# A change to a kernel

A Trainium2 kernel in raw Bass. Each change is traced through the code before it is run; then its result is given, and at the end why.

## The inputs

From the reference program:

~~~python
D_MODEL = 1024
BATCH = 1
SEQ = 256
DEPTH = 1
MEM_LEN = 256
EPS = 1e-6
SSD_HEADS = 16
SSD_HEAD_DIM = 64
SSD_WIDTH = SSD_HEADS * SSD_HEAD_DIM
SSD_GROUPS = 4
SSD_STATE = 128
CONV_WIDTH = 4
SSD_CHUNK = 128
CONV_CH = SSD_WIDTH + 2 * SSD_GROUPS * SSD_STATE
DA_HEADS = 8
DA_HEAD_DIM = 64
DA_V_DIM = 2 * DA_HEAD_DIM
DA_WIDTH = DA_HEADS * DA_V_DIM
Q_BLOCK = 128
NUM_BUCKETS = 32
MAX_DISTANCE = 128
IN_SIZES = (SSD_WIDTH, CONV_CH, SSD_HEADS, DA_WIDTH, DA_WIDTH, DA_WIDTH)
IN_WIDTH = SSD_WIDTH + CONV_CH + SSD_HEADS + 3 * DA_WIDTH
MIX_WIDTH = SSD_WIDTH + DA_WIDTH
CROSS_HEADS = 4
CROSS_HEAD_DIM = D_MODEL // CROSS_HEADS
D_FF = 2816
DEPTH_2 = 2
N_MIXERS = 4
N_MEM = 256
NEG = -1e30
D_FF_2 = ((8 * D_MODEL // 3 + 255) // 256) * 256
POOL_WINDOWS = (2, 4, 8, 16)
POOL_GROUP = D_MODEL // len(POOL_WINDOWS)
NSA_HEADS = 16
NSA_KV_HEADS = 4
NSA_HEAD_DIM = D_MODEL // NSA_HEADS
NSA_CMP_BLOCK = 32
NSA_CMP_STRIDE = 16
NSA_SEL_BLOCK = 64
NSA_N_SELECT = 16
def setup_inputs(seed=0):
    out = dict(first_inputs(seed))
    for name, value in second_inputs(seed + 1).items():
        if name != "x":
            out[name + "_2"] = value
    return out
def setup_inputs(seed=0):
    import zlib
    import numpy as np
    out = dict(_drawn_inputs(seed))
    spreads = {}
    factors = {'norm_ffn1_w': 4.556,
     'conv_b': 6.933,
     'd_skip': 6.235,
     'ssd_norm_w': 4.716,
     'lambda_k1': 3.31,
     'lambda_k2': 2.981,
     'subln_w': 6.307,
     'norm_cross_w': 8.0,
     'norm_mem_w': 8.0,
     'norm_ffn2_w': 8.0,
     'ffn1_norm_2': 5.314,
     'mix_norm_2': 3.936,
     'xattn_norm_2': 8.0,
     'mem_norm_2': 8.0,
     'ffn2_norm_2': 6.51,
     'pool_b_2': 3.233,
     'nsa_cmp_pos_2': 2.759,
     'final_norm_2': 2.806}
    for name, (base, spread) in spreads.items():
        noise = np.random.default_rng([zlib.crc32(name.encode()), seed]).standard_normal(out[name].shape)
        drawn = base * np.exp(spread * noise) if base else spread * noise
        out[name] = __import__('jax').numpy.asarray(drawn.astype(out[name].dtype))
    for name, factor in factors.items():
        out[name] = (out[name] * factor).astype(out[name].dtype)
    return out
~~~

## The kernel

This version passes the check below. Parts that the changes do not touch are left out, as marked.

~~~python
from contextlib import ExitStack
import math
import numpy as np
import concourse.bass as bass
from concourse import mybir
F32 = mybir.dt.float32
F32R = mybir.dt.float32r
BF16 = mybir.dt.bfloat16
ALU = mybir.AluOpType
ACT = mybir.ActivationFunctionType
AX_X = mybir.AxisListType.X
P = 128
S = 256
# ... lines 14 to 43 left out
DOUBLE = 4
COLS = {}
def _cols():
    at = 0
# ... lines 48 to 56 left out
K_IDENT, K_TRIU, K_SEGMASK, K_CAUSAL, K_CMPMASK, K_ANYVIS, K_ONES, K_LATER, K_PAIR, K_INVCNT, NCONST = 0, 128, 256, 384, 640, 672, 674, 802, 930, 932, 996
# ... lines 58 to 73 left out
class Position:
    def __init__(self):
# ... lines 76 to 80 left out
        self.stat = 0
# ... lines 82 to 89 left out
def program(nc, weights, cols, consts, rows, dtw, w2c, relb, onehot, x_in, mems, out, toep):
# ... lines 91 to 93 left out
    with ctx:
        def sb(name, shape, dt=F32):
            return ctx.enter_context(nc.sbuf_tensor(name, shape, dt))
        def sem(name):
            return ctx.enter_context(nc.semaphore(name))
        raw = sb("raw", [P, RAW, 2048])
        w_hi = sb("w_hi", [P, SPL, 2048], F32R)
        w_lo = sb("w_lo", [P, SPL, 2048], F32R)
        x = sb("x", [P, KC, S])
        xT = sb("xT", [P, KC, 2, S], F32R)
        xT_hi, xT_lo = xT[:, :, 0, :], xT[:, :, 1, :]
        mT_hi = sb("mT_hi", [P, KC, S], F32R)
        mT_lo = sb("mT_lo", [P, KC, S], F32R)
# ... lines 107 to 120 stand in the diff
        minus_half = sb("minus_half", [P, 16])
        small = sb("small", [P, 512])
        dtw_hi = sb("dtw_hi", [P, KC, 64], F32R)
        dtw_lo = sb("dtw_lo", [P, KC, 64], F32R)
        arena = sb("arena", [P, ARENA])
        PS = ctx.enter_context(nc.psum_tensor("PS", [P, 8, 512], F32))
        def area(at, *shape):
# ... lines 128 to 139 left out
        rcol, var, var2 = (stat[:, i:i + 2] for i in (0, 4, 6))
        r1, r2 = stat[:, 8:10], stat[:, 10:12]
        mcols, mvar = stat[:, 12:16], stat[:, 16:20]
# ... lines 143 to 147 left out
        ident = con[:, K_IDENT:K_IDENT + P]
# ... lines 149 to 170 left out
        def heads(v, n, w):
            return v.unsqueeze(2).broadcast_to([P, n, w])
# ... lines 173 to 195 left out
        xlo_ready = sem("xlo_ready")
        mhi_ready = sem("mhi_ready")
        mlo_ready = sem("mlo_ready")
        sq_ready = sem("sq_ready")
        sq2_ready = sem("sq2_ready")
        pool_step = sem("pool_step")
        acc_ready = sem("acc_ready")
# ... lines 203 to 209 stand in the diff
        scaled = sem("scaled")
        normed = sem("normed")
        bank_free = [sem(f"bank_free{i}") for i in range(4)]
        gain_ready = sem("gain_ready")
        msq_ready = sem("msq_ready")
        macc_ready = sem("macc_ready")
# ... lines 216 to 222 stand in the diff
        x_logits = sem("x_logits")
        x_max = sem("x_max")
        x_exp = sem("x_exp")
        x_prob = sem("x_prob")
        x_turned = sem("x_turned")
        x_probT = sem("x_probT")
        x_pv = sem("x_pv")
# ... lines 230 to 244 left out
        up_side = sem("up_side")
        gate_taken = sem("gate_taken")
        up_taken = sem("up_taken")
# ... lines 248 to 251 left out
        hlo_ready = sem("hlo_ready")
# ... lines 253 to 341 left out
        def _(sp):
# ... lines 343 to 346 left out
            sp.dma_start(con[:], consts).then_inc(setup, 16)
# ... lines 348 to 363 left out
        def _(pool):
# ... lines 365 to 373 left out
            def chain(instruction):
                steps[0] += 1
                instruction.then_inc(pool_step, 1)
                pool.wait_ge(pool_step, steps[0])
# ... lines 378 to 385 left out
            def statistic(dst, double=False, chunks=KC):
                n = at.stat
                for c in range(1, chunks):
                    pool.wait_ge(sq_ready, KC * n + c + 1)
                    last = pool.tensor_tensor(acc[:, 0, :], sq[:, 0, :] if c == 1 else acc[:, 0, :], sq[:, c, :], ALU.add)
                    if c < chunks - 1 or double:
                        chain(last)
                for c in range(1, KC if double else 1):
                    pool.wait_ge(sq2_ready, c + 1)
                    last = pool.tensor_tensor(acc[:, 1, :], sq2[:, 0, :] if c == 1 else acc[:, 1, :], sq2[:, c, :], ALU.add)
# ... lines 396 to 399 left out
                if not double:
# ... lines 401 to 408 left out
                at.stat += 1
            def memory_statistics():
# ... lines 411 to 413 left out
                for i in range(2):
# ... lines 415 to 418 left out
                    pool.tensor_tensor(acc[:, i, :], v[:, 0, :], v[:, 1, :], ALU.add).then_inc(macc_ready, 1)
                pool.wait_ge(mvar_ready, 1)
                pool.tensor_tensor(mcols, mvar, minus_half[:, 0:4], ALU.pow).then_inc(mcol_ready, 1)
# ... lines 422 to 424 left out
            for i, stage in enumerate(STAGES):
# ... lines 426 to 434 left out
                if stage == "mixer":
# ... lines 436 to 438 left out
                    pool.wait_ge(rrow_ready, at.stat)
                    pool.dma_start(both[:], bass.AP(tensor=toep.tensor, offset=0, ap=[[1, P], [384, 4], [1, S]])
# ... lines 441 to 444 left out
                    pool.dma_start(area(A_BIAS, 4, S),
                                   bass.AP(tensor=toep.tensor, offset=4 * 384, ap=[[1, P], [384, 4], [1, S]])
# ... lines 447 to 460 left out
        def _(pe):
            at = Position()
            def mm3(out, lh, ll, rh, rl, start, stop):
                pe.matmul(out, lh, rh, start=start, stop=False, skip_group_check=True)
                pe.matmul(out, lh, rl, start=False, stop=False, skip_group_check=True)
                return pe.matmul(out, ll, rh, start=False, stop=stop, skip_group_check=True)
# ... lines 467 to 479 left out
            def statistic_sums(double=False, bank=0):
                pe.wait_ge(acc_ready, at.stat + 1)
                for j in range(4 if double else 2):
                    last = pe.matmul(PS[:, bank, j:j + 1], acc[:, j // 2, (j % 2) * P:(j % 2 + 1) * P],
                                     con[:, K_ONES:K_ONES + 1], start=True, stop=True, skip_group_check=True)
                last.then_inc(sum_done, 1)
            def square_sums(bank):
                for c in (5, 6, None, 7):
                    if c is None:
                        pe.wait_ge(acc_ready, at.stat + 1)
                    else:
                        pe.wait_ge(sq_ready, KC * at.stat + c + 1)
                    v = acc[:, 0, :] if c is None else sq[:, c, :]
                    for j in range(2):
# ... lines 494 to 505 stand in the diff
                split_done = xlo_ready if src == "x" else mlo_ready
                pe.wait_ge(lo_ready, n + 1)
                for part, first in ((0, 0), (0, 4), (1, 0), (1, 4)) if fresh is None else ((0, 0), (1, 0), (0, 4), (1, 4)):
                    for k in range(first, first + 4):
                        if fresh is not None and part == 0:
                            pe.wait_ge(split_done, fresh * KC + k + 1)
# ... lines 512 to 540 left out
            def ffn():
                n0, f0 = at.tile, at.ffn
                double = at.norm - 1 == DOUBLE
                def down(n, slot, p, i, start, stop):
                    pe.wait_ge(hlo_ready, f0 + i + 1)
                    accumulate(n, slot, h_hi[:, p], h_lo[:, p], start, stop)
                deferred = double or f0 == 0
                def paired(n, slot, bank, fresh=None, mid=None, halves=False, mid_at=(0, 4)):
                    if halves and fresh is not None:
                        for first in (0, 4):
                            pe.wait_ge(lo_ready if first else first_lo, n + 1)
                            for part in range(2):
                                for k in range(first, first + 4):
                                    pe.wait_ge(xhi_ready, k + 1)
                                    w = k * 256 + part * P
                                    pe.matmul(PS[:, bank + part, 0:S], w_hi[:, slot, w:w + P], xT_hi[:, k, :],
                                              start=k == 0, stop=False, skip_group_check=True)
                                    pe.matmul(PS[:, bank + part, 0:S], w_lo[:, slot, w:w + P], xT_hi[:, k, :],
                                              start=False, stop=k == KC - 1, skip_group_check=True)
                            for part in range(2):
                                for k in range(first, first + 4):
                                    pe.wait_ge(xlo_ready, k + 1)
                                    w = k * 256 + part * P
                                    last = pe.matmul(PS[:, bank + part, S:2 * S], w_hi[:, slot, w:w + P], xT_lo[:, k, :],
                                                     start=False, stop=k == KC - 1, skip_group_check=True)
# ... lines 566 to 569 left out
                    for part, first in ((0, 0), (0, 4), (1, 0), (1, 4)) if fresh is None else ((0, 0), (1, 0), (0, 4), (1, 4)):
                        for k in range(first, first + 4):
# ... lines 572 to 576 left out
                            pe.matmul(PS[:, bank + part, :], w_hi[:, slot, w:w + P],
                                      xT[:, k].rearrange("p a b -> p (a b)"), start=k == 0, stop=False,
                                      skip_group_check=True)
                            last = pe.matmul(PS[:, bank + part, 0:S], w_lo[:, slot, w:w + P], xT_hi[:, k, :],
                                             start=False, stop=k == KC - 1, skip_group_check=True)
# ... lines 582 to 584 left out
                paired(n0, n0 % SPL, 4, at.norm - 1, halves=f0 == 0)
                if deferred:
                    paired(n0 + 1, (n0 + 1) % SPL, 6, halves=f0 == 0)
                    if f0 == 0:
# ... lines 589 to 594 left out
                def pair(it, s, mid=None, first=False, row_inside=False):
                    n = it * 6 + (n0 + 2 + 3 * s)
                    p = (1 + s) % 2
                    pe.wait_ge(gate_taken, it * 2 + (f0 + s + 1))
                    inside = ((lambda: statistic_sums(True)) if double else statistic_row) if row_inside else None
# ... lines 600 to 602 left out
                    pe.wait_ge(up_taken, it * 2 + (f0 + s + 1))
                    inside = (lambda: statistic_row(True)) if row_inside and double else None
                    paired(n + 1, (n0 + 3) % SPL, 6, None, inside, mid_at=(0, 0))
                    if first:
                        pe.wait_ge(rrow_ready, at.stat)
# ... lines 608 to 610 left out
                for a, b in ((1, 2), (2, 4)) if f0 == 0 else ((1, 5),):
                    with pe.Fori(a, b) as it:
                        for s in range(2):
                            pair(it, s)
                if f0 == 0:
                    pe.wait_ge(macc_ready, 2)
                    pe.wait_ge(up_taken, f0 + 9)
                    for j in range(4):
                        last = pe.matmul(PS[:, 7, j:j + 1], acc[:, j // 2, (j % 2) * P:(j % 2 + 1) * P],
                                         con[:, K_ONES:K_ONES + 1], start=True, stop=True, skip_group_check=True)
# ... lines 621 to 632 stand in the diff
                    pe.wait_ge(mrow_ready, 1)
                at.tile += T_FFN
                at.ffn += FI
            def cross():
                q, k, v = area(A_Q, KC, S), area(A_K, KC, S), area(A_V, TT, D)
                s, wT = area(A_XS2, 2, TT, S), area(A_XWT, 2, TT, S)
                p0, h0 = at.proj, at.head
# ... lines 640 to 644 left out
                def logits(h, b):
                    evacuated(f"q{h}")
                    evacuated(f"k{h}")
                    for t in range(TT):
                        for c in range(2):
                            last = pe.matmul(PS[:, b, t * S:(t + 1) * S], q[:, 2 * h + c, t * P:(t + 1) * P],
                                             k[:, 2 * h + c, :], start=c == 0, stop=c == 1, skip_group_check=True)
                    last.then_inc(x_logits, 1)
                def turn_probs(h, b):
                    pe.wait_ge(x_prob, h0 + h + 1)
                    for t in range(TT):
                        for m in range(TT):
                            last = pe.transpose(PS[:, b, m * S + t * P:m * S + (t + 1) * P],
                                                s[:, h % 2, t, m * P:(m + 1) * P], ident)
                    last.then_inc(x_turned, 1)
                def weigh(h, b):
                    evacuated(f"v{h}")
                    pe.wait_ge(x_probT, h0 + h + 1)
                    for c in range(2):
                        at0 = h * X_DIM + c * P
                        for m in range(TT):
                            last = pe.matmul(PS[:, b, c * S:(c + 1) * S], v[:, m, at0:at0 + P], wT[:, h % 2, m, :],
                                             start=m == 0, stop=m == 1, skip_group_check=True)
# ... lines 668 to 677 left out
                pe.wait_ge(rrow_ready, at.stat)
# ... lines 679 to 714 left out
            def pool_cross():
# ... lines 716 to 735 left out
                def logits(h, b):
                    evacuated(f"q{h}")
                    evacuated(f"k{h}")
                    for t in range(TT):
                        for c in range(2):
                            last = pe.matmul(PS[:, b, t * S:(t + 1) * S], q[:, 2 * h + c, t * P:(t + 1) * P],
                                             k[:, 2 * h + c, :], start=c == 0, stop=c == 1, skip_group_check=True)
                    last.then_inc(x_logits, 1)
                def turn_probs(h, b):
                    pe.wait_ge(x_prob, h0 + h + 1)
                    for t in range(TT):
                        for m in range(TT):
                            last = pe.transpose(PS[:, b, m * S + t * P:m * S + (t + 1) * P],
                                                s[:, h % 2, t, m * P:(m + 1) * P], ident)
                    last.then_inc(x_turned, 1)
                def weigh(h, b):
                    evacuated(f"v{h}")
                    pe.wait_ge(x_probT, h0 + h + 1)
                    for c in range(2):
                        at0 = h * X_DIM + c * P
                        for m in range(TT):
                            last = pe.matmul(PS[:, b, c * S:(c + 1) * S], v[:, m, at0:at0 + P], wT[:, h % 2, m, :],
                                             start=m == 0, stop=m == 1, skip_group_check=True)
# ... lines 759 to 766 left out
                pe.wait_ge(rrow_ready, at.stat)
# ... lines 768 to 777 left out
                pe.wait_ge(rrow_ready, at.stat)
# ... lines 779 to 811 left out
            def mixer():
# ... lines 813 to 816 left out
                def turn_xs(j):
# ... lines 818 to 821 left out
                    for m in range(TT):
                        for c in range(2):
                            last = pe.transpose(PS[:, j % 2, m * 256 + c * P:m * 256 + (c + 1) * P],
                                                xsT[:, j % 2, c, m * P:(m + 1) * P], ident)
                    last.then_inc(xs_turned, 1)
                def segment(i):
                    if i >= 2:
                        pe.wait_ge(y_taken, i - 1)
                    pe.matmul(PS[:, i % 2, :], ident16[:], mask16[:].unsqueeze(1).broadcast_to([P, 4, P]),
                              start=True, stop=False, skip_group_check=True)
                    pe.wait_ge(lb_ready, i + 1)
                    pe.matmul(PS[:, i % 2, :], con[:, K_LATER:K_LATER + P], lb[:, i % 2].rearrange("p a b -> p (a b)"),
                              start=False, stop=True, skip_group_check=True).then_inc(seg_done, 1)
                def couple(i):
# ... lines 836 to 838 left out
                    pe.matmul(PS[:, 2 + m, 0:P], bT[:, g, m * P:(m + 1) * P], cT[:, g, m * P:(m + 1) * P],
                              start=True, stop=True, skip_group_check=True).then_inc(cb_done, 1)
                def scan(i):
                    g, m = i // 2, i % 2
                    pe.wait_ge(m_ready, i + 1)
                    for r in range(4):
                        h = 4 * g + r
                        last = pe.matmul(PS[:, m, r * 64:(r + 1) * 64], seg[:, m, r, :],
                                         xdt[:, m, h * 64:(h + 1) * 64], start=True, stop=True, skip_group_check=True)
                    if m == 1:
                        last = pe.matmul(PS[:, m, 256:512], cT[:, g, P:2 * P], prevT[:, g, :],
                                         start=True, stop=True, skip_group_check=True)
                    last.then_inc(y_done, 1)
                def turn_y(g, b):
                    pe.wait_ge(y_scaled, g + 1)
                    for c in range(2):
                        for m in range(TT):
                            last = pe.transpose(PS[:, b, c * 256 + m * P:c * 256 + (m + 1) * P],
                                                xn[:, m, (2 * g + c) * P:(2 * g + c + 1) * P], ident)
                    last.then_inc(y_turned, 1)
                def logits(h, b):
# ... lines 860 to 865 left out
                    for c in range(2):
                        f = slice(64 * c, 64 * c + 64)
                        pe.matmul(PS[:, b + c, 0:P], q[f, e, 0:P], k[f, e, 0:P], start=True, stop=True,
                                  skip_group_check=True)
                        last = pe.matmul(PS[:, b + c, P:3 * P], q[f, e, P:2 * P], k[f, e, :], start=True, stop=True,
                                         skip_group_check=True)
                    last.then_inc(logits_done, 1)
                def turn_probs(h, b):
# ... lines 874 to 876 left out
                    for k in range(3):
                        last = pe.transpose(PS[:, b, k * P:(k + 1) * P], ds[:, h % 2, 0, k * P:(k + 1) * P], ident)
                    last.then_inc(prob_turned, 1)
                def weigh(h, b, taken_o=None):
# ... lines 881 to 888 left out
                    pe.matmul(PS[:, b, P:2 * P], w[:, P:2 * P], v[:, 0, f], start=True, stop=False,
                              skip_group_check=True)
                    pe.matmul(PS[:, b, P:2 * P], w[:, 2 * P:3 * P], v[:, 1, f], start=False, stop=True,
                              skip_group_check=True).then_inc(pv_done, 1)
# ... lines 893 to 909 left out
                pe.wait_ge(rrow_ready, at.stat)
# ... lines 911 to 929 left out
                pe.matmul(PS[:, 3, 64:80], ones, la[:, 0:16], start=True, stop=True,
                          skip_group_check=True).then_inc(lc_done, 1)
# ... lines 932 to 1035 left out
            def nsa():
# ... lines 1037 to 1068 left out
                pe.wait_ge(rrow_ready, at.stat)
# ... lines 1070 to 1124 left out
                def logits(i):
# ... lines 1126 to 1129 left out
                    for a in range(2):
                        o = PS[:, 2 - 2 * (i % 2) + a, :].rearrange("p (b s) -> p b s", b=2)
                        pe.matmul(o[:, :, 0:nk], q[64 * a:64 * a + 64, c, t * P:(t + 1) * P],
                                  kk[64 * a:64 * a + 64, c // 2, :, 0:nk], start=True, stop=False,
                                  skip_group_check=True)
                    for a in range(2):
                        o = PS[:, 2 - 2 * (i % 2) + a, :].rearrange("p (b s) -> p b s", b=2)
                        last = pe.matmul(o[:, :, t * P:(t + 1) * P], ident16[:],
                                         mask16[:].unsqueeze(1).broadcast_to([P, 2, P]), start=False, stop=True,
                                         skip_group_check=True)
# ... lines 1140 to 1215 left out
        def _(act):
# ... lines 1217 to 1274 left out
            def statistic_row(dst, double=False, bank=1):
                act.wait_ge(row_done, at.stat + 1)
# ... lines 1277 to 1282 left out
            def ffn():
                n0, f0 = at.tile, at.ffn
                def silu(p, i):
                    act.wait_ge(silu_in, f0 + i + 1)
                    g = gate[:, p].rearrange("p a b -> p (a b)")
                    act.activation(g, g, ACT.Silu).then_inc(silu_done, 1)
                def hidden_hi(p, i):
                    act.wait_ge(hidden, f0 + i + 1)
# ... lines 1291 to 1302 left out
                double = at.norm - 1 == DOUBLE
# ... lines 1304 to 1341 left out
                if f0 == 0:
                    for s in range(2):
                        pair(4, s)
                    act.wait_ge(mrow_done, 1)
# ... lines 1346 to 1349 left out
            def evacuate(out, func=ACT.Copy, scale=rcol, split_next=True):
                act.wait_ge(rcol_ready, at.stat)
# ... lines 1352 to 1701 left out
            def nsa():
# ... lines 1703 to 1712 left out
                def gelu(i):
                    act.wait_ge(hid_turned, i + 1)
                    for c in range(2):
# ... lines 1716 to 1718 left out
                        else:
                            o = area(A_HIDC + 128 + c * 256, NSA_KV, 4, 16)[:, :, :, 0:NCMP]
                            v = v.unsqueeze(2).broadcast_to([P, NSA_KV, 4, NCMP])
# ... lines 1722 to 1756 left out
                for a in range(2):
                    last = act.activation(vbd[:, :, 64 * a:64 * a + 64],
                                          PS[:, 2, 0:128].rearrange("p (u d) -> p u d", u=2), ACT.Copy,
                                          scale=con[:, K_PAIR + a:K_PAIR + a + 1])
# ... lines 1761 to 1821 left out
        def _(dve):
            at = Position()
            steps = [0]
            def chain(instruction):
                steps[0] += 1
                instruction.then_inc(dve_step, 1)
                dve.wait_ge(dve_step, steps[0])
            def split(n, slot, raw_slot):
                dve.wait_ge(hi_ready, n + 1)
                dve.tensor_tensor(w_lo[:, slot, :], raw[:, raw_slot, :], w_hi[:, slot, :],
                                  ALU.subtract).then_inc(lo_ready, 1)
# ... lines 1833 to 1846 left out
            def low_part(c, src, name, hi, lo, hi_done, lo_done, n):
                dve.wait_ge(hi_done, KC * n + c + 1)
                dve.scalar_tensor_tensor(lo[:, c, :], src[:, c, :], column(name, c), hi[:, c, :],
                                         ALU.mult, ALU.subtract).then_inc(lo_done, 1)
            def first_presplit():
                dve.wait_ge(first_hi, 1)
                dve.tensor_tensor(w_lo[:, 0, 0:1024], raw[:, 0, 0:1024], w_hi[:, 0, 0:1024],
                                  ALU.subtract).then_inc(first_lo, 1)
                dve.wait_ge(setup_gain, 16)
                dve.wait_ge(setup_x, 16)
                for c in range(KC):
                    low_part(c, x, "ffn0", xT_hi, xT_lo, xhi_ready, xlo_ready, 0)
                    if c == 3:
                        dve.wait_ge(hi_ready, 1)
                        dve.wait_ge(first_lo, 1)
                        dve.tensor_tensor(w_lo[:, 0, 1024:2048], raw[:, 0, 1024:2048], w_hi[:, 0, 1024:2048],
                                          ALU.subtract).then_inc(lo_ready, 1)
                dve.wait_ge(first_hi, 2)
                dve.tensor_tensor(w_lo[:, 1, 0:1024], raw[:, 1, 0:1024], w_hi[:, 1, 0:1024],
                                  ALU.subtract).then_inc(first_lo, 1)
                dve.wait_ge(hi_ready, 2)
                dve.wait_ge(first_lo, 2)
                dve.tensor_tensor(w_lo[:, 1, 1024:2048], raw[:, 1, 1024:2048], w_hi[:, 1, 1024:2048],
                                  ALU.subtract).then_inc(lo_ready, 1)
                for n in range(2, SPL):
                    split(n, n, n)
# ... lines 1873 to 1878 stand in the diff
                dve.wait_ge(gain_ready, 1)
                at.norm += 1
                at.split += 1
            def presplit(add, pooled=False, split_last=True, keep=0):
                k = at.norm
                split_too = GAINS[k] != "fnorm"
                for c in range(KC + 2):
# ... lines 1886 to 1906 left out
            def statistic(dst, double=False, bank=0, between=None):
                n = at.stat
                dve.wait_ge(sum_done, n + 1)
                if double:
                    dve.tensor_scalar(var2, PS[:, 0, 2:4], 1.0 / D, None, ALU.mult)
                dve.tensor_scalar(var, PS[:, bank, 0:2], 1.0 / D, EPS, ALU.mult, ALU.add).then_inc(var_ready, 1)
                if between is not None:
                    between()
# ... lines 1915 to 1923 stand in the diff
                b = at.proj % 4
                src = PS[:, 4 + b, :].rearrange("p (a b) -> p a b", a=2)
                for t in range(TT):
                    w = slice(t * P, (t + 1) * P)
                    last = dve.tensor_tensor(out[:, :, w][:, :, ::-1], src[:, :, w],
                                             row[:, w].unsqueeze(1).broadcast_to([P, 2, P]), ALU.mult)
                last.then_inc(bank_free[b], 1)
# ... lines 1931 to 1933 left out
            def evacuate(out, row, factor=None, split_next=True):
# ... lines 1935 to 1937 left out
                row2 = row.unsqueeze(1).broadcast_to([P, 2, S])
# ... lines 1939 to 1950 left out
            def ffn():
                n0, f0 = at.tile, at.ffn
                row2 = rrow[:].unsqueeze(1).broadcast_to([P, 2, S])
                def gate_sum(p, i):
                    dve.wait_ge(gate_side, f0 + i + 1)
                    dve.tensor_tensor(gate[:, p], gate[:, p], PS[:, 4:6, 0:S], ALU.add).then_inc(gate_taken, 1)
                def scaled_gate(p, i, add=True):
                    if add:
                        gate_sum(p, i)
                    dve.wait_ge(gate_taken, f0 + i + 1)
                    dve.tensor_tensor(gate[:, p], gate[:, p], row2, ALU.mult).then_inc(silu_in, 1)
                def up_sum(p, i):
                    dve.wait_ge(up_side, f0 + i + 1)
                    dve.tensor_tensor(hid[:, p], hid[:, p], PS[:, 6:8, 0:S], ALU.add).then_inc(up_taken, 1)
                def product(p, i, add=True):
                    if add:
                        up_sum(p, i)
                    dve.wait_ge(up_taken, f0 + i + 1)
                    dve.tensor_tensor(hid[:, p], hid[:, p], row2, ALU.mult).then_inc(up_scaled, 1)
                    dve.wait_ge(up_scaled, f0 + i + 1)
                    dve.wait_ge(silu_done, f0 + i + 1)
                    dve.tensor_tensor(hid[:, p], hid[:, p], gate[:, p], ALU.mult).then_inc(hidden, 1)
                def hidden_lo(p, i):
                    dve.wait_ge(hhi_ready, f0 + i + 1)
                    dve.tensor_tensor(h_lo[:, p], hid[:, p], h_hi[:, p], ALU.subtract).then_inc(hlo_ready, 1)
                double = at.norm - 1 == DOUBLE
                if double:
                    gate_sum(0, 0)
                    up_sum(0, 0)
                    dve.wait_ge(acc_ready, at.stat + 1)
# ... lines 1981 to 1983 left out
                elif f0 == 0:
# ... lines 1985 to 1991 left out
                if not double:
                    up_sum(0, 0)
                dve.wait_ge(rrow_ready, at.stat)
                scaled_gate(0, 0, False)
                product(0, 0, False)
                if not double:
                    next_split()
                hidden_lo(0, 0)
                def normed_residual(c0):
                    if double:
                        for c in range(c0, c0 + 2):
                            dve.scalar_tensor_tensor(x[:, c, :], x[:, c, :], column("bnorm", c), acc[:, 1, :],
# ... lines 2004 to 2018 left out
                for a, b in ((0, 2), (2, 4)) if f0 == 0 else ((0, 4),):
                    with dve.Fori(a, b) as it:
                        for s in range(2):
                            pair(it, s)
                if f0 == 0:
                    dve.wait_ge(msum_done, 1)
# ... lines 2025 to 2035 stand in the diff
                normed_residual(4)
                pair(4, 1, True)
                normed_residual(6)
                at.tile = n0 + T_FFN
                late[0] = 2
                at.ffn += FI
            def mixer():
# ... lines 2043 to 2057 left out
                def take_xs(j):
# ... lines 2059 to 2063 left out
                    dve.tensor_tensor(xdt[:, :, f].rearrange("p m (a b) -> p m a b", a=4), src,
                                      dt4.unsqueeze(3).broadcast_to([P, TT, 4, 64]), ALU.mult)
                    dve.tensor_tensor(xn[:, :, f].rearrange("p m (a b) -> p m a b", a=4), src,
                                      skip.unsqueeze(1).unsqueeze(3).broadcast_to([P, TT, 4, 64]),
                                      ALU.mult).then_inc(xs_taken, 1)
                def spread(i):
# ... lines 2070 to 2073 left out
                    dve.tensor_tensor(lb[:, m], con[:, K_TRIU:K_TRIU + P].unsqueeze(1).broadcast_to([P, 4, P]),
                                      heads(la[:, h:h + 4], 4, P), ALU.mult).then_inc(lb_ready, 1)
                def coupled(i):
                    dve.wait_ge(cb_done, i + 1)
                    dve.wait_ge(e_ready, i + 1)
                    dve.tensor_tensor(seg[:, i % 2], seg[:, i % 2],
                                      PS[:, 2 + i % 2, 0:P].unsqueeze(1).broadcast_to([P, 4, P]),
                                      ALU.mult).then_inc(m_ready, 1)
                def take_y(i):
# ... lines 2083 to 2086 left out
                    if m == 1:
                        last = dve.tensor_tensor(y_tmp.rearrange("p (a b) -> p a b", a=4),
                                                 PS[:, m, 256:512].rearrange("p (a b) -> p a b", a=4),
                                                 heads(from_start[:, 4 * g:4 * g + 4], 4, 64), ALU.mult)
# ... lines 2091 to 2095 left out
                def y_low(g, b):
                    for c in range(2 * g, 2 * g + 2):
                        dve.wait_ge(y_hi, 2 * g + 2)
                        dve.scalar_tensor_tensor(mT_lo[:, c, :], PS[:, b, (c % 2) * S:(c % 2 + 1) * S],
                                                 column("ssd_norm", c), mT_hi[:, c, :], ALU.mult, ALU.subtract
                                                 ).then_inc(y_lo, 1)
                def biased(h, b):
                    p = h % 2
                    table = both if h < 4 else area(A_BIAS, 4, S)
# ... lines 2105 to 2108 left out
                    for t in range(TT):
                        nk, at0 = (t + 1) * P, t * P
                        bias = table[:, h % 4, (1 - t) * P:(1 - t) * P + nk]
                        last = dve.scalar_tensor_tensor(ds[:, p, :, at0:at0 + nk], PS[:, b:b + 2, at0:at0 + nk],
                                                        DA_DIM ** -0.5, bias.unsqueeze(1).broadcast_to([P, 2, nk]),
# ... lines 2114 to 2119 left out
                def combine(h):
# ... lines 2121 to 2127 left out
                    chain(dve.tensor_tensor(second, second, neg_lam.broadcast_to([P, 2]), ALU.mult))
# ... lines 2129 to 2133 left out
                def o_low(h, b):
                    dve.wait_ge(o_hi, h + 1)
                    src = PS[:, b, 256:512].rearrange("p (m i) -> p m i", m=TT)
                    dve.scalar_tensor_tensor(o_parts(h, h_lo, mT_lo), src[:, :, ::-1], subln2, o_parts(h, h_hi, mT_hi),
                                             ALU.mult, ALU.subtract).then_inc(o_lo, 1)
                def prepared():
# ... lines 2140 to 2145 left out
                    dve.tensor_copy(ident16[:], ident).then_inc(n_masks, 1)
                    dve.tensor_copy(mask16[:], con[:, K_SEGMASK:K_SEGMASK + P]).then_inc(n_masks, 1)
# ... lines 2148 to 2151 left out
                dve.wait_ge(rrow_ready, at.stat)
# ... lines 2153 to 2166 left out
                dve.tensor_scalar(dt_v, dt_u, 1.0, None, ALU.subtract).then_inc(dt_step, 1)
                dve.wait_ge(dt_step, 3)
                chain(dve.tensor_tensor(dt_v, dt_e, dt_v, ALU.subtract))
# ... lines 2170 to 2174 left out
                dve.scalar_tensor_tensor(la.rearrange("p (a b) -> p a b", a=2), dt_v.rearrange("p (a b) -> p a b", a=2),
                                         -1.0, a_exp.unsqueeze(1).broadcast_to([P, 2, 16]),
                                         ALU.mult, ALU.mult).then_inc(la_ready, 1)
                chain(dve.tensor_tensor(neg_lam, lam_e[:, 1:2], lam_e[:, 0:1], ALU.subtract))
# ... lines 2179 to 2187 left out
                dve.tensor_tensor(to_end, PS[:, 3, 64:80], lc[:, 0:16], ALU.subtract).then_inc(lc_ready, 1)
# ... lines 2189 to 2208 left out
                dve.tensor_tensor(area(A_XDTE, 16, 64), xdt[:, 0, :].rearrange("p (a b) -> p a b", a=16),
                                  heads(to_end, 16, 64), ALU.mult).then_inc(xdt_ready, 1)
# ... lines 2211 to 2289 left out
            def pool_cross():
# ... lines 2291 to 2311 left out
                def probability(h):
# ... lines 2313 to 2315 left out
                    dve.tensor_tensor(s[:, p], s[:, p], heads(rsum[:, p, 0:2], 2, S), ALU.mult).then_inc(x_prob, 1)
                def result_lo(h, b):
                    dve.wait_ge(x_ohi, h0 + h + 1)
                    dve.tensor_tensor(h_lo[:, h % 2].rearrange("p a b -> p (a b)"), PS[:, b, :],
                                      h_hi[:, h % 2].rearrange("p a b -> p (a b)"), ALU.subtract).then_inc(x_olo, 1)
# ... lines 2321 to 2328 left out
                dve.wait_ge(rrow_ready, at.stat)
# ... lines 2330 to 2350 left out
                dve.wait_ge(rrow_ready, at.stat)
# ... lines 2352 to 2390 left out
            def nsa():
# ... lines 2392 to 2403 left out
                def block_lo(i):
                    hi, lo = blk_parts(i)
                    dve.wait_ge(blk_hi, i + 1)
                    dve.tensor_tensor(lo, area(A_BLK, 2, 960)[:, i, :], hi, ALU.subtract).then_inc(blk_ready, 1)
                def prepared():
                    dve.tensor_copy(mask16[:], con[:, K_CAUSAL + P:K_CAUSAL + 2 * P]).then_inc(n_masks, 1)
# ... lines 2410 to 2413 left out
                dve.wait_ge(rrow_ready, at.stat)
# ... lines 2415 to 2444 left out
                dve.tensor_tensor(rows16, rows16, heads(cmp_max, 32, 16), ALU.subtract).then_inc(cmp_shifted, 1)
# ... lines 2446 to 2449 left out
                both = cmp_sum.rearrange("p (a b) -> p a b", a=2)
                chain(dve.tensor_tensor(both, both, gt[:, :, 0:48:3], ALU.mult))
                dve.tensor_tensor(rows16, rows16, heads(cmp_sum, 32, 16), ALU.mult).then_inc(cmp_prob, 1)
# ... lines 2453 to 2456 left out
                def probability(j):
# ... lines 2458 to 2465 left out
                    dve.tensor_tensor(v, v, heads(n_rate[:, p, :], 4, nk), ALU.mult).then_inc(n_prob, 1)
# ... lines 2467 to 2478 left out
                for i in range(2, n + 3):
# ... lines 2480 to 2491 left out
                    if i >= 4 and i % 2 == 0:
                        c = (i - 4) // 2
                        dve.wait_ge(n_ohi, c + 1)
                        dve.tensor_tensor(mT_lo[:, c, :], PS[:, 4 + c % 2, 0:S], mT_hi[:, c, :],
                                          ALU.subtract).then_inc(n_olo, 1)
# ... lines 2497 to 2501 left out
            def cross():
# ... lines 2503 to 2513 left out
                def probability(h):
# ... lines 2515 to 2517 left out
                    dve.tensor_tensor(s[:, p], s[:, p], heads(rsum[:, p, 0:2], 2, S), ALU.mult).then_inc(x_prob, 1)
                def result_lo(h, b):
                    dve.wait_ge(x_ohi, h0 + h + 1)
                    dve.tensor_tensor(h_lo[:, h % 2].rearrange("p a b -> p (a b)"), PS[:, b, :],
                                      h_hi[:, h % 2].rearrange("p a b -> p (a b)"), ALU.subtract).then_inc(x_olo, 1)
# ... lines 2523 to 2525 left out
                dve.wait_ge(rrow_ready, at.stat)
# ... lines 2527 to 2561 left out
            for i, stage in enumerate(STAGES):
# ... lines 2563 to 2577 left out
                elif stage == "finalnorm":
                    statistic(rcol, bank=4)
                    dve.wait_ge(row_done, at.stat)
                    for c in range(0, KC, 2):
                        dve.wait_ge(scaled, c + 2)
                        dve.tensor_tensor(x[:, c:c + 2, :], x[:, c:c + 2, :],
                                          PS[:, 5, 0:S].unsqueeze(1).broadcast_to([P, 2, S]), ALU.mult).then_inc(normed, 1)
# ... lines 2585 to 2600 left out
def _constants():
    con = np.zeros((P, NCONST), np.float32)
# ... lines 2603 to 2630 left out
def kernel(**inp):
# ... lines 2632 to 2643 left out
    for stage in STAGES:
# ... lines 2645 to 2647 left out
        elif stage == "cross":
            k, v, q, o = crosses[n_cross]
            n_cross += 1
            parts = {"q": _tiles_k1024(q), "k": _tiles_k1024(k), "v": _tiles_k1024(v)}
# ... lines 2652 to 2656 left out
        elif stage == "poolx":
# ... lines 2658 to 2660 left out
            parts = {"q": _tiles_k1024(q), "k": _tiles_k1024(k), "v": _tiles_k1024(v)}
# ... lines 2662 to 2684 left out
        at, n = COLS[name]
        cols[:, at:at + n] = _feature_cols(v)
    con, onehot = _constants()
# ... lines 2688 to 2703 left out
~~~

## The check

Each version is built for the chip and then run in the instruction-level simulator with its race detector on. The run must end, and the outputs must be finite and agree with the reference within bounds. A version can fail by a data race, a semaphore race, a deadlock, NaN or inf, wrong values, a read of memory that it has not written, or a refusal by the build. The simulator fills memory that was never written with NaN and refuses most reads of bytes that still belong to an earlier tile. The race detector takes semaphore waits and drains, with what follows from them, as order. Queue order serves between TensorE's matmuls and transposes, except in the row-tile case below; on another engine it does not order a compute instruction's write after an earlier compute instruction's read, whatever the distance. It also counts as data races, when nothing orders them, two engines on one PSUM bank and 32-partition quadrant, reads included; two matmuls from different row tiles of one tiling mode into one bank and quadrant; and two Pool instructions in which different Q7 cores both read or both write the same 16 partitions, the cores being counted from each operand's start partition. A wait on an engine's compute instruction covers its earlier compute instructions. Most reads of SBUF or PSUM bytes last written under another tensor's name are refused, padding included.

## Change 1, to the kernel above

~~~diff
--- before.py
+++ after.py
@@ -107,14 +107,17 @@
         h_hi = sb("h_hi", [P, 2, 2, S], F32R)
         h_lo = sb("h_lo", [P, 2, 2, S], F32R)
         both = sb("both", [P, 4, S])
-        acc, diag = both[:, 0:2, :], both[:, 2:4, :]
+        acc = both[:, 0:2, :]
         rrow = sb("rrow", [P, S])
         mrows = sb("mrows", [P, 2, S])
         stat = sb("stat", [P, 20])
         col = sb("col", [P, NCOLS])
+        con_at = -(-nc.sbuf_base // 32) * 32
         con = sb("con", [P, NCONST])
+        ident_r = nc.alloc_sbuf_tensor_at("ident_r", [P, P], F32R, offset=con_at + 4 * K_IDENT)
         row = sb("row", [P, NROWS])
         ident16 = sb("ident16", [P, P], BF16)
+        parts = sb("parts", [P, 2, 4], F32R)
         mask16 = sb("mask16", [P, P], BF16)
         csm = sb("csm", [P, 96])
         sums = sb("sums", [P, 80])
@@ -203,7 +206,7 @@
         sum_done = sem("sum_done")
         var_ready = sem("var_ready")
         rcol_ready = sem("rcol_ready")
-        diag_ready = sem("diag_ready")
+        parts_ready = sem("parts_ready")
         row_done = sem("row_done")
         rrow_ready = sem("rrow_ready")
         chunk_done = sem("chunk_done")
@@ -216,7 +219,7 @@
         msum_done = sem("msum_done")
         mvar_ready = sem("mvar_ready")
         mcol_ready = sem("mcol_ready")
-        mdiag_ready = sem("mdiag_ready")
+        mparts_ready = sem("mparts_ready")
         mrow_done = sem("mrow_done")
         mrow_ready = sem("mrow_ready")
         mstat_landed = sem("mstat_landed")
@@ -494,12 +497,17 @@
                         last = pe.matmul(PS[:, bank, j:j + 1], v[:, j * P:(j + 1) * P], con[:, K_ONES:K_ONES + 1],
                                          start=c == 5 and j == 0, stop=c == 7, skip_group_check=True)
                 last.then_inc(sum_done, 1)
+            def rows_of_columns(bank, n):
+                for j in range(n):
+                    o = PS[:, bank, j * P:(j + 1) * P]
+                    pe.matmul(o, parts[:, 0, j:j + 1].broadcast_to([P, P]), ident_r[:], start=True, stop=False,
+                              skip_group_check=True)
+                    last = pe.matmul(o, parts[:, 1, j:j + 1].broadcast_to([P, P]), ident_r[:], start=False, stop=True,
+                                     skip_group_check=True)
+                return last
             def statistic_row(double=False, bank=1):
-                pe.wait_ge(diag_ready, at.stat + 1)
-                for j in range(2 if double else 1):
-                    last = pe.matmul(PS[:, bank, j * S:(j + 1) * S], con[:, K_ONES:K_ONES + P], diag[:, j, :],
-                                     start=True, stop=True, skip_group_check=True)
-                last.then_inc(row_done, 1)
+                pe.wait_ge(parts_ready, at.stat + 1)
+                rows_of_columns(bank, 4 if double else 2).then_inc(row_done, 1)
                 at.stat += 1
             def proj(n, slot, bank, src, rows_out, fresh=None, mid=None, mid2=None):
                 hi, lo = (xT_hi, xT_lo) if src == "x" else (mT_hi, mT_lo)
@@ -621,12 +629,8 @@
                     last.then_inc(msum_done, 1)
                     pair(4, 0, lambda: pe.wait_ge(mvar_ready, 1))
                     pair(4, 1)
-                    pe.wait_ge(mdiag_ready, 1)
-                    pe.wait_ge(up_taken, f0 + 11)
-                    for i in range(2):
-                        last = pe.matmul(PS[:, 6, i * S:(i + 1) * S], con[:, K_ONES:K_ONES + P], diag[:, i, :],
-                                         start=True, stop=True, skip_group_check=True)
-                    last.then_inc(mrow_done, 1)
+                    pe.wait_ge(mparts_ready, 1)
+                    rows_of_columns(6, 4).then_inc(mrow_done, 1)
                 at.norm += 1
                 down(n0 + T_FFN - 1, (n0 + T_FFN - 1) % SPL, 0, FI - 1, False, True)
                 if f0 == 0:
@@ -1873,6 +1877,7 @@
                 dve.wait_ge(dtw_hi_ready, 1)
                 dve.tensor_tensor(dtw_lo[:], dtw_raw, dtw_hi[:], ALU.subtract).then_inc(dtw_ready, 1)
                 dve.wait_ge(setup, 32)
+                dve.tensor_copy(ident_r[:], ident)
                 dve.tensor_tensor(column("pool_bs", 0, 8), column("pool_b", 0, 8), column("pool_s", 0, 8), ALU.mult)
                 dve.tensor_tensor(column("bnorm_ffn2", 0, 8), column("bnorm", 0, 8), column("ffn2", 0, 8),
                                   ALU.mult).then_inc(gain_ready, 1)
@@ -1915,9 +1920,9 @@
                 dve.wait_ge(rcol_ready, n + 1)
                 pair = [r1, dst] if double else [dst]
                 for j, v in enumerate(pair):
-                    last = dve.tensor_tensor(diag[:, j, :].rearrange("p (a b) -> p a b", a=2),
-                                             ident.unsqueeze(1).broadcast_to([P, 2, P]), heads(v, 2, P), ALU.mult)
-                last.then_inc(diag_ready, 1)
+                    chain(dve.tensor_copy(parts[:, 0, 2 * j:2 * j + 2], v))
+                    last = dve.tensor_tensor(parts[:, 1, 2 * j:2 * j + 2], v, parts[:, 0, 2 * j:2 * j + 2], ALU.subtract)
+                last.then_inc(parts_ready, 1)
                 at.stat += 1
             def evacuate_reversed(out, row, split_next=True):
                 dve.wait_ge(tile_used, at.tile + 1)
@@ -2025,11 +2030,8 @@
                     dve.tensor_scalar(mvar, PS[:, 7, 0:4], 1.0 / D, EPS, ALU.mult, ALU.add).then_inc(mvar_ready, 1)
                     pair(4, 0)
                     dve.wait_ge(mcol_ready, 1)
-                    for i in range(2):
-                        last = dve.tensor_tensor(diag[:, i, :].rearrange("p (a b) -> p a b", a=2),
-                                                 ident.unsqueeze(1).broadcast_to([P, 2, P]),
-                                                 heads(mcols[:, 2 * i:2 * i + 2], 2, P), ALU.mult)
-                    last.then_inc(mdiag_ready, 1)
+                    chain(dve.tensor_copy(parts[:, 0, :], mcols))
+                    dve.tensor_tensor(parts[:, 1, :], mcols, parts[:, 0, :], ALU.subtract).then_inc(mparts_ready, 1)
                 else:
                     normed_residual(2)
                     pair(4, 0)
~~~

### Trace

1. The hunks in order.
   - `both[:, 2:4, :]` loses the name `diag`. `con_at` is taken from `nc.sbuf_base`. `ident_r`, F32R [128,128], is placed at `con_at + 4 * K_IDENT`, and `parts`, F32R [128,2,4], is new.
   - `diag_ready` becomes `parts_ready`, and `mdiag_ready` becomes `mparts_ready`.
   - PE gets `rows_of_columns(bank, n)`, and `statistic_row` calls it with 2 or 4 columns on `bank`.
   - In PE `ffn`, the memory rows in bank 6 come from `rows_of_columns(6, 4)`. The lines `pe.wait_ge(mdiag_ready, 1)` and `pe.wait_ge(up_taken, f0 + 11)` go, and `pe.wait_ge(mparts_ready, 1)` comes.
   - DVE setup gains `dve.tensor_copy(ident_r[:], ident)`.
   - DVE `statistic` fills `parts` where it filled `diag`.
   - DVE `ffn` fills `parts` from `mcols`.

2. The arithmetic of `rows_of_columns`. The stationary operand is column j of `parts` repeated 128 times, and the moving operand is the identity. Since a matmul is `lhsT.T @ rhs`, out[m, n] = sum over k of parts[k, j] * I[k, n] = parts[n, j]. The high part is a copy rounded to F32R and the low part is the remainder `v - hi`, so the two matmuls add up to v. With n = 4 the columns 0:512 of one bank are filled, 2 KiB in all. In the double case j = 0,1 carry `r1` and j = 2,3 carry `dst`, the same layout as before (0:S and S:2S). The values are right.

3. Could four groups in one bank spoil each other? The Trainium skill's PSUM page says that a first matmul clears the bits of the whole bank but leaves the data. Group j runs start=True, then start=False, and is complete before group j+1 starts. The later clear leaves finished sums alone. Closed.

4. Same-engine dependence on `parts`. `chain(dve.tensor_copy(parts[:, 0, ...], v))` increments `dve_step` and waits for it, so the subtraction reads a finished high part. For j = 1 of the double case, the copy goes to other columns. `last.then_inc(parts_ready, 1)` covers the earlier instructions too. `v` is `r1` or `dst`, guarded by `dve.wait_ge(rcol_ready, n + 1)`; `mcols` is guarded by `dve.wait_ge(mcol_ready, 1)`. All fine.

5. Rewriting `parts` while PE still reads it? After the first statistic, DVE passes `dve.wait_ge(rrow_ready, at.stat)`, which follows `row_done`, before it gets to the memory parts. A later statistic waits on `sum_done`, which PE raises after the memory rows in its own program. Both rewrites are ordered.

6. Who writes `ident_r` before PE reads it? `dve.tensor_copy(ident_r[:], ident)` stands after `dve.wait_ge(setup, 32)`, and every `parts_ready` and `mparts_ready` comes from a later DVE instruction. A wait on these covers the copy. The order is closed.

7. Under which name are those bytes read later? If `con` starts at `con_at`, `ident_r` occupies columns 0:128 of `con`, which is `ident`. After the copy those bytes were last written as `ident_r`. Then `pe.transpose(..., ident)` in `turn_xs` and `dve.tensor_copy(ident16[:], ident)` in `prepared` of the mixer read them as `con`. By the stated check such a read is refused. Whether the allocator really puts `con` at `con_at` is not printed. This is a candidate fault, met at the mixer or later.

8. The removed wait on bank 6. Is `up_taken` at f0 + 11 still implied by something? With f0 = 0, index 0 is the first tile. PE's `pair(it, s)` waits for `up_taken` at 2*it + s + 1 and then runs `paired(n + 1, ..., 6, ...)`, which writes banks 6 and 7 for up index 2*it + s + 1.
   - First trips: `pair(0, 0)` needs 1 and writes index 1; `pair(0, 1)` needs 2 and writes index 2.
   - Middle: `pair(2, 0)` needs 5 and writes index 5.
   - Last: `pair(4, 0)` needs 9 and writes index 9; `pair(4, 1)` needs 10 and writes index 10.

   Index 10 in banks 6 and 7 is read by DVE's `up_sum(p, 10)`: `dve.tensor_tensor(hid[:, p], hid[:, p], PS[:, 6:8, 0:S], ALU.add).then_inc(up_taken, 1)`. That is the increment which takes `up_taken` to 11.

9. Does `mparts_ready` come after that read? The DVE order in this branch is: `mvar`, `pair(4, 0)`, `dve.wait_ge(mcol_ready, 1)`, the copy and subtraction into `parts` with `mparts_ready`, then `normed_residual(4)` and `pair(4, 1, True)`. DVE takes index 0 before the loops, eight indices in `Fori(0, 2)` and `Fori(2, 4)`, index 9 in `pair(4, 0)` and index 10 in `pair(4, 1, True)`. The body of DVE's `pair` is left out, but the counts of 1 + 8 + 2 = 11 taken tiles and PE's waits agree with one tile per pair. So `mparts_ready` reaches 1 before `up_sum(p, 10)` is issued.

10. The order on PE. After the matmuls of `pair(4, 1)`, PE waits only for `mparts_ready` at 1, then writes PS[:, 6, 0:512] with start=True. The `down` inside a pair can wait for an older hidden tile only; the one for `FI - 1` is printed after the memory rows. Nothing printed holds the new write until `up_sum(p, 10)` has read bank 6. DVE's read of PS[:, 6:8, 0:256] and PE's write to PS[:, 6, 0:512] touch the same bank, all four quadrants and the same bytes. DVE's `up_side` wait orders only the up matmuls before the read, not the memory rows after it. The accesses are unordered, and the sum for index 10 may take row values as well.

11. The remaining bank users. `statistic_row` keeps the bank argument and its single wait, now on `parts_ready`, which is raised at the point where `diag_ready` was. No wait other than `up_taken` was dropped. Operands of the new matmuls are SBUF F32R on both sides, with PSUM fp32 output, and space grows by 32 bytes per partition.

12. Weighing. The unordered pair on bank 6 holds on every schedule, because no semaphore links the read to the write, and it lies in the f0 == 0 feed-forward, ahead of the mixer's transposes. The identity bytes under two names come later and depend on placement. A data race on PSUM bank 6, PE writing the memory rows against DVE's last `up_sum`, is the forecast.

Verdict before the run: it fails with a data race (chance of passing: 5 in 100).

### Result

The version failed with a data race.

~~~text
PsumBankConflict: PSUM bank conflict (core 0): PE WRITE(PS) and the earlier Activation READ(PS) both use PSUM bank 6, partitions 0-31, and nothing orders them: the earlier instruction is Activation instruction #100 and engine PE is only synchronized with Activation instructions through #96.
Prior Instruction I-11168 : ACT Activation wait:S[hlo_ready]>=9 out=[dt.float32@arena_set+3072:[[16908, 128], [1, 512]]] in=[dt.float32@PS_set+3328:[[4096, 128], [512, 2], [1, 256]], 0, 1, 0] func=ActivationFunctionType.Copy  update:S[up_side]++1
Current Instruction I-1656 :  PE Matmult wait:S[mparts_ready]>=1 out=[dt.float32@PS_set+3072:[[4096, 128], [1, 128]]] in=[dt.float32r@ident_r_49_set:[[128, 128], [1, 128]], dt.float32r@parts_set:[[8, 128], [0, 128]]] start_tensor_calc=True stop_tensor_calc=False tile_size=(128, 128) tile_position=(0, 0) 
~~~

## Trying a fix

Steps 8 to 10 found the dropped `up_taken` wait. Here ACT #100 reads bank 6 at columns 256:512 and raises `up_side`; I-1656 waits only for `mparts_ready`, with PE synchronized through #96. `up_taken` at `f0 + 11` must return: `up_sum` raises it after `up_side`, covering both readers.

~~~diff
--- before.py
+++ after.py
@@ -631,4 +631,5 @@
                     pair(4, 1)
                     pe.wait_ge(mparts_ready, 1)
+                    pe.wait_ge(up_taken, f0 + 11)
                     rows_of_columns(6, 4).then_inc(mrow_done, 1)
                 at.norm += 1
~~~

The wait returns to the place it held in the passing version. DVE reaches tile 10 without needing `mrow_done`, so no cycle is added, and both readers of bank 6 finish before the memory rows. What remains is step 7: `ident_r` may share bytes with `con`, whose identity the mixer reads later under the other name. That possible refusal weighs heavily against the try. Chance of passing: 52 in 100.

The patched version read memory that it had not written, or went out of bounds.

~~~text
RuntimeError: Attempt to read data for sbuf tensor con (id: 20) accessed memory that's potentially conflicting with
  - ident_r_49 (line 117, 
~~~

### A second try, on top of the first

The run shows the bank 6 fault gone; another that it hid now shows, the one step 7 named as a candidate. A read of `con` met bytes last written as `ident_r_49`; the message is cut after "line 117,". `con_at` rounds `nc.sbuf_base` up to 32 just before `con` is placed, and `K_IDENT` is 0, so `ident_r` covers columns 0:128 of `con`. DVE setup runs `dve.tensor_copy(ident_r[:], ident)`; any later read through `ident`, as in `turn_xs` or the copy to `ident16`, finds bytes last written under the other name. The `alloc_sbuf_tensor_at` line set it off. A repair can give the F32R identity its own bytes; 512 per partition suffice, all readers stay as printed, and no other printed tensor is placed by offset.

~~~diff
--- before.py
+++ after.py
@@ -113,7 +113,6 @@
         stat = sb("stat", [P, 20])
         col = sb("col", [P, NCOLS])
-        con_at = -(-nc.sbuf_base // 32) * 32
         con = sb("con", [P, NCONST])
-        ident_r = nc.alloc_sbuf_tensor_at("ident_r", [P, P], F32R, offset=con_at + 4 * K_IDENT)
+        ident_r = sb("ident_r", [P, P], F32R)
         row = sb("row", [P, NROWS])
         ident16 = sb("ident16", [P, P], BF16)
~~~

With separate bytes, `con` is read only as its DMA wrote it, and `ident_r` is written by DVE before any `parts_ready` or `mparts_ready`. The new risk is space: the arena pitch is 16908 words, or 67632 bytes. With three slots each for `raw`, `w_hi` and `w_lo`, which is likely, the printed tensors take about 209200 bytes of about 212,800. That leaves about 3,600 for `col`, `row` and the added 512, probably enough. Accuracy should hold. Chance of passing: 76 in 100.

The patched version passed the check.

The run confirms that both faults are gone and that the tensors fit. It does not show how much space is left, nor was the patched version run on a chip. The first try's wait cures the race on bank 6. The second try removes the shared bytes that the check refuses; it mends no wrong value, for the copy had written the same zeros and ones over `ident`. It gives up the shared placement, at 512 bytes per partition, and PE again waits for the last up tile before the memory rows. The slot counts in the space total, and DVE reaching tile 10 without `mrow_done`, rested partly on left-out lines.

## Why change 1 failed

The check states both rules: two engines on one PSUM bank and quadrant need an order, reads included, and most reads of bytes last written under another tensor's name are refused. `up_taken` and a single name protected these lines before.

On a chip the first fault can do harm: by the Trainium skill's PSUM page, a TensorE write and a ScalarE read that meet in one bank and quadrant at the same time raise an error, and the read mostly returns wrong data. The second fault is one of the check's rule on names: the bytes hold the same identity under either name.

The trace in hindsight. The verdict before the run was right. Steps 8 to 10 decided it, and the count of 1 + 8 + 2 = 11 holds.

Step 10 is false in "orders only the up matmuls before the read": the message shows `up_side` raised by the ACT Copy, which reads bank 6 itself. The trace therefore named DVE's read, where the checker met ACT's first. DVE's read is just as unordered, by the code.

Step 7's candidate was a real second fault. The first run stopped in the first feed-forward, ahead of it; the run of the first try met it. The patched version gives `ident_r` its own tensor. Step 9 rested on the left-out body of DVE's `pair`.

To carry over. When an edit replaces matmuls into a PSUM bank and drops a wait beside them, check that the remaining waits, directly or through other engines, order every other engine's last access to that bank and quadrant before the new write, and not only the making of the new operands. When it lays a second tensor over live bytes, check under which name each later read takes them.
